# A change to a kernel

A Trainium2 kernel in raw Bass. Each change is traced through the code before it is run; then its result is given, and at the end why.

## The inputs

From the reference program:

~~~python
D_MODEL = 2048
BATCH = 1
SEQ = 256
DEPTH = 1
RET_QK_DIM = 128
RET_V_DIM = 256
RET_HEADS = D_MODEL // RET_V_DIM
RET_QK_WIDTH = RET_HEADS * RET_QK_DIM
RET_WIDTH = RET_HEADS * RET_V_DIM
CHUNK = 128
DIFF_HEAD_DIM = 128
DIFF_V_DIM = 2 * DIFF_HEAD_DIM
DIFF_HEADS = D_MODEL // DIFF_V_DIM
DIFF_QK_WIDTH = DIFF_HEADS * 2 * DIFF_HEAD_DIM
DIFF_WIDTH = DIFF_HEADS * DIFF_V_DIM
Q_BLOCK = 128
ROPE_THETA = 10000.0
NORM_EPS = 1e-6
SUBLN_EPS = 1e-5
SPLIT_SIZES = (RET_QK_WIDTH, RET_QK_WIDTH, RET_WIDTH, RET_WIDTH,
               DIFF_QK_WIDTH, DIFF_QK_WIDTH, DIFF_WIDTH, DIFF_WIDTH,
               D_MODEL, D_MODEL)
SPLIT_POINTS = tuple(int(v) for v in np.cumsum(SPLIT_SIZES)[:-1])
IN_WIDTH = int(sum(SPLIT_SIZES))
kernel_name = 'hybrid_retention_diffattn_gated_block'
_drawn_inputs = setup_inputs
def setup_inputs(seed: int = 0) -> dict:
    key = jax.random.key(seed)
    ks = jax.random.split(key, 12)
    f32 = jnp.float32
    x = jax.random.normal(ks[0], (BATCH, SEQ, D_MODEL), f32)
    norm_w = 1.0 + 0.02 * jax.random.normal(ks[1], (DEPTH, D_MODEL), f32)
    w_in = jax.random.normal(ks[2], (DEPTH, D_MODEL, IN_WIDTH), f32) * D_MODEL ** -0.5
    w_ret_up = jax.random.normal(ks[3], (DEPTH, RET_WIDTH, D_MODEL), f32) * RET_WIDTH ** -0.5
    w_diff_up = jax.random.normal(ks[4], (DEPTH, DIFF_WIDTH, D_MODEL), f32) * DIFF_WIDTH ** -0.5
    w_out = jax.random.normal(ks[5], (DEPTH, D_MODEL, D_MODEL), f32) * D_MODEL ** -0.5
    lambda_q1 = 0.1 * jax.random.normal(ks[6], (DEPTH, DIFF_HEAD_DIM), f32)
    lambda_k1 = 0.1 * jax.random.normal(ks[7], (DEPTH, DIFF_HEAD_DIM), f32)
    lambda_q2 = 0.1 * jax.random.normal(ks[8], (DEPTH, DIFF_HEAD_DIM), f32)
    lambda_k2 = 0.1 * jax.random.normal(ks[9], (DEPTH, DIFF_HEAD_DIM), f32)
    subln_w = 1.0 + 0.02 * jax.random.normal(ks[10], (DEPTH, DIFF_V_DIM), f32)
    final_norm_w = 1.0 + 0.02 * jax.random.normal(ks[11], (D_MODEL,), f32)
    return {'x': x, 'norm_w': norm_w, 'w_in': w_in, 'w_ret_up': w_ret_up,
            'w_diff_up': w_diff_up, 'w_out': w_out, 'lambda_q1': lambda_q1,
            'lambda_k1': lambda_k1, 'lambda_q2': lambda_q2, 'lambda_k2': lambda_k2,
            'subln_w': subln_w, 'final_norm_w': final_norm_w}
def setup_inputs(seed=0):
    import zlib
    import numpy as np
    out = dict(_drawn_inputs(seed))
    spreads = {}
    factors = {'norm_w': 3.48,
     'lambda_q1': 30.988,
     'lambda_q2': 4.15,
     'lambda_k2': 5.648,
     'subln_w': 22.432,
     'final_norm_w': 8.457,
     'lambda_k1': 2.671}
    for name, (base, spread) in spreads.items():
        noise = np.random.default_rng([zlib.crc32(name.encode()), seed]).standard_normal(out[name].shape)
        drawn = base * np.exp(spread * noise) if base else spread * noise
        out[name] = jnp.asarray(drawn.astype(out[name].dtype))
    for name, factor in factors.items():
        out[name] = (out[name] * factor).astype(out[name].dtype)
    return out
~~~

## The kernel

This version passes the check below. Parts that the changes do not touch are left out, as marked.

~~~python
from contextlib import ExitStack
import numpy as np
import concourse.bass as bass
from concourse import mybir
P = 128
F32 = mybir.dt.float32
F32R = mybir.dt.float32r
ALU = mybir.AluOpType
ACT = mybir.ActivationFunctionType
AX_X = mybir.AxisListType.X
TOKENS, D = 256, 2048
BLOCKS = TOKENS // P
KT = D // P
COLS = 512
KU = 2
UNITS = KT // KU
RING = 4
AHEAD = 3
GROUPS_D = D // COLS
QK = 128
V = 256
HEADS = D // V
QT = COLS // QK
RQ, RK, RV, RZ = 0, 1024, 2048, 4096
DQ, DK, DV, DZ = 6144, 8192, 10240, 12288
G_RET, G_DIFF = 14336, 16384
LAM_INIT = 0.2
NORM_EPS, SUBLN_EPS = 1e-6, 1e-5
MOST_NEGATIVE = -3.4028234663852886e38
RET_ITS, RET_G = 2, 8
UP_ITS, UP_G = 2, 2
DIFF_ITS, DIFF_G = 4, 5
U_RET = 0
U_UP = U_RET + RET_ITS * RET_G * UNITS
U_DIFF = U_UP + UP_ITS * UP_G * UNITS
U_TAIL = U_DIFF + DIFF_ITS * DIFF_G * UNITS
U_OUT = U_TAIL + GROUPS_D * UNITS
U_END = U_OUT + GROUPS_D * UNITS
X_HALVES = 2
X_NORM_STEPS = 3
FIRST = UNITS - AHEAD
WARM_UPS = 20
# ... lines 43 to 55 left out
def ret_uses(it, j):
    return it * 4 + (1 + j)
def up_uses(it, j):
    return it + (9 + j)
def diff_uses_low(it, j):
    return it * 2 + (11 + j)
def diff_uses_high(it, j):
    return it * 4 + (9 + j)
def tail_uses_low(j):
    return 19 + j
def tail_banks(g):
    return 2 - 2 * (g % 2)
def tail_uses_high(j):
    return 25 + j
def diff_fills_67(it, j):
    return it * 3 + (9 + j)
def build(nc, x, x_t, norm_w, w_in, w_ret_up, w_diff_up, w_out, lambda_q1, lambda_k1, lambda_q2,
# ... lines 73 to 76 left out
    with ExitStack() as ctx:
        def sb(name, shape, dt=F32):
            return ctx.enter_context(nc.sbuf_tensor(name, shape, dt))
        def sem(name):
            return ctx.enter_context(nc.semaphore(name))
        raw = sb("raw", [P, RING, KU, COLS])
        w_hi = sb("w_hi", [P, RING, KU, COLS], F32R)
        w_lo = sb("w_lo", [P, RING, KU, COLS], F32R)
        xt_hi = sb("xt_hi", [P, KT, TOKENS], F32R)
        xt_lo = sb("xt_lo", [P, KT, TOKENS], F32R)
        ot_hi = sb("ot_hi", [P, KT, TOKENS], F32R)
        ot_lo = sb("ot_lo", [P, KT, TOKENS], F32R)
        mixed = sb("mixed", [P, BLOCKS, D])
        gate = sb("gate", [P, BLOCKS, D])
# ... lines 91 to 97 left out
        zs = sb("zs", [P, BLOCKS, 2 * COLS])
# ... lines 99 to 104 left out
        junk = sb("junk", [P, 2, COLS], mybir.dt.bfloat16)
# ... lines 106 to 114 left out
        x_ms = sb("x_ms", [P, BLOCKS])
        x_rstd = sb("x_rstd", [P, BLOCKS])
        minus_half = sb("minus_half", [P, 2])
        eps_sb = sb("eps_sb", [P, 4])
        warm = sb("warm", [P, 2])
        ss = sb("ss", [P, 2, 2])
        ms = sb("ms", [P, 2, 2])
        rstd = sb("rstd", [P, 2, 2])
        row_max = sb("row_max", [P, 2, 4])
        neg_max = sb("neg_max", [P, 2, 4])
        row_sum = sb("row_sum", [P, 2, 4])
        inv_sum = sb("inv_sum", [P, 2, 4])
        h_ss = sb("h_ss", [P, BLOCKS, GROUPS_D])
        h_sum = sb("h_sum", [P, BLOCKS])
        h_ms = sb("h_ms", [P, BLOCKS])
        h_rstd = sb("h_rstd", [P, BLOCKS])
        xt_raw = mixed[:, :, :].rearrange("p b n -> p (b n)").rearrange("p (k t) -> p k t", k=KT)
        bank = [ctx.enter_context(nc.psum_tensor(f"bank{b}", [P, COLS], F32)) for b in range(8)]
        xt_landed = [sem(f"xt_landed{j}") for j in range(UNITS)]
        norm_w_landed = sem("norm_w_landed")
        x_landed = sem("x_landed")
        rope_landed = [sem("ret_rope_landed"), sem("diff_rope_landed")]
        decay_landed = sem("decay_landed")
        lambda_landed = sem("lambda_landed")
        tables_landed = sem("tables_landed")
        half_landed = sem("half_landed")
        half_hi_ready = sem("half_hi_ready")
        raw_landed = [sem(f"raw_landed{s}") for s in range(RING)]
        hi_ready = sem("hi_ready")
        units_split = sem("units_split")
        units_done = sem("units_done")
        filled = [sem(f"filled{b}") for b in range(8)]
# ... lines 147 to 163 left out
        squares_done = sem("squares_done")
        ms_ready = sem("ms_ready")
        rstd_ready = sem("rstd_ready")
        ot_hi_ready = sem("ot_hi_ready")
        scores_seen = sem("scores_seen")
        neg_max_ready = sem("neg_max_ready")
        exp_done = sem("exp_done")
        comb_step = sem("comb_step")
        attn_ready = sem("attn_ready")
        mixed_ready = sem("mixed_ready")
        mt_hi_ready = sem("mt_hi_ready")
        x_again = sem("x_again")
        h_ready = sem("h_ready")
        h_squared = sem("h_squared")
        h_weighted = sem("h_weighted")
        h_norm_step = sem("h_norm_step")
        y_even = sem("y_even")
        y_odd = sem("y_odd")
        stored = sem("stored")
        def scores_t(m):
            return probs[:, m * 3 * P:(m + 1) * 3 * P]
        def attn_of(a):
            return v_sb[:, a, COLS:COLS + 3 * P]
        def attn_t(a):
            return zs[:, a, COLS:COLS + 3 * P]
        def load_x_t(eng, j, pairs):
            ks = slice(KU * j, KU * (j + pairs))
            eng.dma_start(xt_raw[:, ks, :], x_t[:, ks, :]).then_inc(xt_landed[j], 16)
        def load_rope(eng, kinds, landed):
            eng.dma_start(rope_sb[:, kinds, :, :], rope[kinds].rearrange("s (b p) c -> p s b c", p=P)) \
               .then_inc(landed, 16)
        block = ctx.enter_context(nc.Block())
        @block.sync
        def _(sp):
            def load_unit(w, n, u, col):
                s = u % RING
                sp.wait_ge(units_split, 2 * (n + 1))
                if n == 0:
                    sp.dma_start(raw[:, s, 0, :], w[:, 0, col:col + COLS]).then_inc(half_landed, 16)
                    sp.dma_start(raw[:, s, 1:KU, :], w[:, 1:KU, col:col + COLS]).then_inc(raw_landed[s], 16)
                else:
                    sp.dma_start(raw[:, s, :, :], w[:, u * KU:(u + 1) * KU, col:col + COLS]) \
                      .then_inc(raw_landed[s], 16)
            for g, (name, col) in enumerate(weight_groups()):
                for u in range(UNITS):
                    n = g * UNITS + u
                    if n in (2, 3):
                        load_x_t(sp, n, 1)
                    if n in (4, 5):
                        load_x_t(sp, 2 * n - 4, 2)
                    load_unit(weight[name], n, u, col)
                    if n in (7, 8):
                        b = n - 7
                        sp.dma_start(gate[:, b, :], x[b * P:(b + 1) * P, :]).then_inc(x_landed, 16)
                    if n == 9:
                        load_rope(sp, slice(0, 1), rope_landed[0])
                    if n == 33:
                        load_rope(sp, slice(1, 3), rope_landed[1])
                    if n == 14:
                        sp.dma_start(decay_sb[:], decay).then_inc(decay_landed, 16)
                    if n == 34:
                        sp.dma_start(sub08[:, :], subln_w.broadcast_to([P, V])).then_inc(tables_landed, 16)
                        sp.dma_start(causal_sb[:], causal).then_inc(tables_landed, 16)
                    if n == 35:
                        sp.dma_start(lam_a[0:1, :], lambda_q1).then_inc(lambda_landed, 16)
                        sp.dma_start(lam_a[1:2, :], lambda_q2).then_inc(lambda_landed, 16)
                        sp.dma_start(lam_b[0:1, :], lambda_k1).then_inc(lambda_landed, 16)
                        sp.dma_start(lam_b[1:2, :], lambda_k2).then_inc(lambda_landed, 16)
            for b in range(BLOCKS):
                for i in range(GROUPS_D // 2):
                    for y_ready in (y_even, y_odd):
                        c = 2 * i + (y_ready is y_odd)
                        sp.wait_ge(y_ready, b * (GROUPS_D // 2) + i + 1)
                        cols = slice(c * COLS, (c + 1) * COLS)
                        sp.dma_start(out[b * P:(b + 1) * P, cols], mixed[:, b, cols]).then_inc(stored, 16)
            sp.wait_ge(stored, 16 * BLOCKS * GROUPS_D)
        @block.gpsimd
        def _(pool):
            pool.memset(ident[:], 0.0).then_inc(ident_ready, 1)
            pool.memset(minus_half[:], -0.5).then_inc(pool_consts_ready, 1)
            pool.memset(eps_sb[:, 0:2], NORM_EPS).then_inc(pool_consts_ready, 1)
            pool.memset(eps_sb[:, 2:4], SUBLN_EPS).then_inc(pool_consts_ready, 1)
            pool.wait_ge(pool_consts_ready, 3)
            pool.wait_ge(ident_ready, 1)
            pool.affine_select(out=ident[:], in_=ident[:], compare_op=ALU.not_equal, fill=1.0, base=0,
                               pattern=[[-1, P]], channel_multiplier=1).then_inc(ident_ready, 1)
            pool.wait_ge(x_squared, BLOCKS)
            pool.tensor_tensor(x_sum[:, :], x_part[:, 0, :], x_part[:, 1, :], ALU.add).then_inc(x_norm_step, 1)
            pool.wait_ge(x_norm_step, 1)
            pool.tensor_scalar(x_ms[:, :], x_sum[:, :], 1.0 / D, NORM_EPS, ALU.mult, ALU.add) \
                .then_inc(x_norm_step, 1)
            pool.wait_ge(x_norm_step, 2)
            pool.tensor_tensor(x_rstd[:, :], x_ms[:, :], minus_half[:, :], ALU.pow).then_inc(x_norm_step, 1)
            pool.wait_ge(x_norm_step, X_NORM_STEPS)
            for kinds, landed in ((slice(0, 1), rope_landed[0]), (slice(1, 3), rope_landed[1])):
                pool.wait_ge(landed, 16)
                for b in range(BLOCKS):
                    pool.tensor_scalar(rope_sb[:, kinds, b, :], rope_sb[:, kinds, b, :], x_rstd[:, b:b + 1], 1.0,
                                       ALU.mult, ALU.mult).then_inc(rope_ready, 1)
            def head_rstd(count, m, eps):
                pool.wait_ge(squares_done, count + 1)
                pool.tensor_tensor(ms[:, m % 2, :], ss[:, m % 2, :], eps, ALU.add) \
                    .then_inc(ms_ready, 1)
                pool.wait_ge(ms_ready, count + 1)
                pool.tensor_tensor(rstd[:, m % 2, :], ms[:, m % 2, :], minus_half[:, :], ALU.pow) \
                    .then_inc(rstd_ready, 1)
            for it in range(RET_ITS):
                for m in range(4):
                    head_rstd(it * 4 + m, m, eps_sb[:, 0:2])
            for it in range(DIFF_ITS):
                pool.wait_ge(sub_ready, 1)
                for b in range(BLOCKS):
                    pool.wait_ge(drained[b], diff_uses_low(it, 0) + 1)
                    z = zs[:, b, 0:COLS].rearrange("p (a e) -> p a e", a=2)
                    pool.tensor_tensor(z, z, sub08[:, :].unsqueeze(1).broadcast_to([P, 2, V]), ALU.mult) \
                        .then_inc(z_weighted, 1)
                for a in range(2):
                    head_rstd(it * 2 + (HEADS + a), a, eps_sb[:, 2:4])
            pool.wait_ge(x_again, 32)
            for j in range(GROUPS_D - 1):
                cols = slice(j * COLS, (j + 1) * COLS)
                for b in range(BLOCKS):
                    pool.wait_ge(h_ready, 2 * j + b + 1)
                    pool.tensor_tensor(mixed[:, b, cols], gate[:, b, cols], zs[:, :, :].rearrange("p b n -> p (b n)")[:, cols],
                                       ALU.mult).then_inc(h_weighted, 1)
            for b in range(BLOCKS):
                pool.wait_ge(h_norm_step, 3 * b + 2)
                pool.tensor_tensor(h_rstd[:, b:b + 1], h_ms[:, b:b + 1], minus_half[:, 0:1], ALU.pow) \
                    .then_inc(h_norm_step, 1)
        @block.scalar
        def _(act):
            act.dma_start(xt_raw[:, 0, :], x_t[:, 0, :]).then_inc(xt_landed[0], 16)
            act.dma_start(norm_col[:, :], norm_w).then_inc(norm_w_landed, 16)
            act.dma_start(xt_raw[:, 1:KU, :], x_t[:, 1:KU, :]).then_inc(xt_landed[0], 16)
            load_x_t(act, 1, 1)
            act.wait_ge(pool_consts_ready, 3)
            act.activation(warm[:, :], minus_half[:, :], ACT.Sigmoid)
            def split_hi(n, u):
                s = u % RING
                act.wait_ge(units_done, n + 1)
                act.wait_ge(raw_landed[s], (n - s) * 4 + 16)
                act.activation(w_hi[:, s, :, :], raw[:, s, :, :], ACT.Copy).then_inc(hi_ready, 1)
            def group_done(n_last):
                act.wait_ge(units_done, n_last + (RING + 1))
            def read_qk(dst, b, fills):
                act.wait_ge(filled[4 + b], fills + 1)
                act.activation(dst[:, :, b * P:(b + 1) * P],
                               bank[4 + b][:, :].rearrange("p (m t) -> p m t", m=QT), ACT.Copy) \
                   .then_inc(drained[4 + b], 1)
            def sigmoid_z(n_last, banks, half):
                group_done(n_last)
                for b in range(BLOCKS):
                    act.activation(zs[:, b, half * COLS:(half + 1) * COLS], bank[banks + b][:, :], ACT.Sigmoid,
                                   scale=x_rstd[:, b:b + 1]) \
                       .then_inc(z_sigmoid, 1)
            def read_v(n_last, banks, half):
                group_done(n_last)
                for b in range(BLOCKS):
                    act.activation(v_sb[:, b, half * COLS:(half + 1) * COLS], bank[banks + b][:, :], ACT.Copy,
                                   scale=x_rstd[:, b:b + 1]) \
                       .then_inc(drained[banks + b], 1)
            def sigmoid_gate(n_last, banks, dst, col):
                group_done(n_last)
                for b in range(BLOCKS):
                    act.activation(dst[:, b, col:col + COLS], bank[banks + b][:, :], ACT.Sigmoid,
                                   scale=x_rstd[:, b:b + 1]) \
                       .then_inc(drained[banks + b], 1)
            def squares(m, fills):
                act.wait_ge(filled[6 + m % 2], fills + 1)
                for b in range(BLOCKS):
                    last = act.activation(junk[:, m % 2, b * V:(b + 1) * V], bank[6 + m % 2][:, b * V:(b + 1) * V], ACT.Square,
                                          scale=V ** -0.5, accum_out=ss[:, m % 2, b:b + 1])
                last.then_inc(squares_done, 1)
            def read_ot_hi(m, head, fills):
                act.wait_ge(filled[4 + m % 2], fills + 1)
                act.activation(ot_hi[:, head * 2:head * 2 + 2, :],
                               bank[4 + m % 2][:, :].rearrange("p (k t) -> p k t", k=2), ACT.Copy) \
                   .then_inc(ot_hi_ready, 1)
            def xt_hi_tile(k):
                act.activation(xt_hi[:, k, :], xt_raw[:, k, :], ACT.Copy, scale=norm_col[:, k:k + 1]) \
                   .then_inc(xt_hi_ready, 1)
            def square_x(b):
                act.wait_ge(x_landed, 16 * (b + 1))
                for h in range(X_HALVES):
                    part = gate[:, b, h * (D // X_HALVES):(h + 1) * (D // X_HALVES)]
                    last = act.activation(part, part, ACT.Square, accum_out=x_part[:, h, b:b + 1])
                last.then_inc(x_squared, 1)
            act.wait_ge(half_landed, 16)
            act.activation(w_hi[:, 0, 0, :], raw[:, 0, 0, :], ACT.Copy).then_inc(half_hi_ready, 1)
            act.wait_ge(norm_w_landed, 16)
            act.wait_ge(xt_landed[0], 32)
# ... lines 355 to 400 left out
            for it in range(DIFF_ITS):
                n0 = it * (DIFF_G * UNITS) + U_DIFF
                for s in range(FIRST, FIRST + DIFF_G * UNITS):
# ... lines 404 to 411 left out
                    if s in (24, 26):
                        a = (s - 24) // 2
                        act.wait_ge(neg_max_ready, it * 2 + (a + 1))
                        for j, (c0, c1) in enumerate(((0, 256), (256, 512), (512, 640), (640, 768))):
                            p = probs[:, a * 6 * P + c0:a * 6 * P + c1]
                            last = act.activation(p, p, ACT.Exp, bias=neg_max[:, a, j:j + 1],
                                                  accum_out=row_sum[:, a, j:j + 1])
                        last.then_inc(exp_done, 1)
                    if s == 27:
                        sigmoid_z(n0 + 23, 0, 0)
                    if s in (30, 32):
                        a = (s - 30) // 2
                        act.wait_ge(filled[4 + a], diff_uses_high(it, 2) + 1)
                        act.activation(attn_t(a), bank[4 + a][:, 0:3 * P], ACT.Copy).then_inc(drained[4 + a], 1)
                    if s == 32:
                        read_v(n0 + 31, 2, 0)
# ... lines 428 to 431 left out
            def read_mt_hi(j, half):
                act.wait_ge(filled[4 + half], tail_uses_high(j) + 1)
                k = 4 * j + 2 * half
                act.activation(xt_hi[:, k:k + 2, :], bank[4 + half][:, :].rearrange("p (k t) -> p k t", k=2),
                               ACT.Copy).then_inc(mt_hi_ready, 1)
            def square_h(j, b):
                act.wait_ge(h_ready, 2 * j + b + 1)
                if j or b:
                    act.wait_ge(h_squared, 2 * j + b)
                act.activation(junk[:, b, :], gate[:, b, j * COLS:(j + 1) * COLS], ACT.Square,
                               accum_out=h_ss[:, b, j:j + 1]).then_inc(h_squared, 1)
            for s in range(FIRST, 2 * GROUPS_D * UNITS):
                if U_TAIL + s + AHEAD < U_END:
                    split_hi(U_TAIL + s + AHEAD, (s + AHEAD) % UNITS)
                g, u = s // UNITS, s % UNITS
                if 1 <= g <= GROUPS_D and u == 2:
                    read_mt_hi(g - 1, 0)
                    read_mt_hi(g - 1, 1)
                if g == GROUPS_D and u == 5:
                    act.wait_ge(mixed_ready, 2 * GROUPS_D)
                    act.dma_start(gate[:, :, :], x.rearrange("(b p) n -> p b n", p=P)).then_inc(x_again, 16)
                    act.dma_start(zs[:, :, :].rearrange("p b n -> p (b n)"), final_norm_w.rearrange("(a n) -> a n", a=1).broadcast_to([P, D])) \
                       .then_inc(x_again, 16)
                if g > GROUPS_D and u == 1:
                    for b in range(BLOCKS):
                        square_h(g - GROUPS_D - 1, b)
            for b in range(BLOCKS):
                square_h(GROUPS_D - 1, b)
                act.wait_ge(h_weighted, 2 * (GROUPS_D - 1) + b + 1)
                act.wait_ge(h_norm_step, 3 * b + 3)
                for c in (1, 3):
                    y = mixed[:, b, c * COLS:(c + 1) * COLS]
                    act.activation(y, y, ACT.Copy, scale=h_rstd[:, b:b + 1]).then_inc(y_odd, 1)
        @block.vector
        def _(dve):
            dve.sem_inc(units_split, 2 * RING)
            for b in range(8):
                dve.sem_inc(drained[b], 1)
            def split_lo(n, u):
                s = u % RING
                dve.wait_ge(hi_ready, n + 1)
                dve.tensor_tensor(w_lo[:, s, :, :], raw[:, s, :, :], w_hi[:, s, :, :].bitcast(F32), ALU.subtract) \
                   .then_inc(units_split, 2)
            def group_done(n_last):
                dve.wait_ge(units_done, n_last + (RING + 1))
            def rotate(kind, r, banks, uses, b, first=False):
                if not first:
                    dve.wait_ge(rot_ready, r)
# ... lines 480 to 486 left out
                dve.tensor_tensor(rot_sin[:, :].rearrange("p (m s d) -> p m s d", s=2, d=64),
                                  src[:, :].rearrange("p (m s d) -> p m s d", s=2, d=64)[:, :, ::-1, :],
                                  sin, ALU.mult).then_inc(drained[banks + b], 1)
                dve.wait_ge(rot_parts, r + 1)
                dve.wait_ge(drained[banks + b], uses + 1)
                dve.tensor_tensor(rot[:, b, :], rot_cos[:, :], rot_sin[:, :], ALU.add).then_inc(rot_ready, 1)
            def gate_z(count, banks, half):
                for b in range(BLOCKS):
                    z = zs[:, b, half * COLS:(half + 1) * COLS]
                    dve.wait_ge(z_sigmoid, count + (b + 1))
                    dve.scalar_tensor_tensor(out=z, in0=z, scalar=x_rstd[:, b:b + 1], in1=bank[banks + b][:, :],
                                             op0=ALU.mult, op1=ALU.mult).then_inc(drained[banks + b], 1)
            def norm_head(m, head, zcol):
                src = bank[6 + m % 2]
                dve.wait_ge(rstd_ready, head + 1)
                for b in range(BLOCKS):
                    last = dve.scalar_tensor_tensor(
                        out=normed[:, m % 2, b, :], in0=src[:, b * V:(b + 1) * V],
                        scalar=rstd[:, m % 2, b:b + 1], in1=zs[:, b, zcol:zcol + V],
                        op0=ALU.mult, op1=ALU.mult)
                last.then_inc(drained[6 + m % 2], 1)
            def read_ot_lo(m, head, count):
                dve.wait_ge(ot_hi_ready, count + 1)
                dve.tensor_tensor(ot_lo[:, head * 2:head * 2 + 2, :],
                                  bank[4 + m % 2][:, :].rearrange("p (k t) -> p k t", k=2),
                                  ot_hi[:, head * 2:head * 2 + 2, :].bitcast(F32), ALU.subtract) \
                   .then_inc(drained[4 + m % 2], 1)
# ... lines 514 to 516 left out
            def xt_lo_tile(k):
                dve.wait_ge(xt_hi_ready, k + 1)
                dve.scalar_tensor_tensor(out=xt_lo[:, k, :], in0=xt_raw[:, k, :], scalar=norm_col[:, k:k + 1],
                                         in1=xt_hi[:, k, :].bitcast(F32), op0=ALU.mult, op1=ALU.subtract) \
                   .then_inc(xt_lo_ready, 1)
            dve.wait_ge(half_hi_ready, 1)
            dve.tensor_tensor(w_lo[:, 0, 0, :], raw[:, 0, 0, :], w_hi[:, 0, 0, :].bitcast(F32), ALU.subtract) \
               .then_inc(units_split, 1)
            for k in range(KU):
                xt_lo_tile(k)
            dve.wait_ge(hi_ready, 1)
            dve.tensor_tensor(w_lo[:, 0, 1:KU, :], raw[:, 0, 1:KU, :], w_hi[:, 0, 1:KU, :].bitcast(F32), ALU.subtract) \
               .then_inc(units_split, 1)
            for j in range(1, UNITS):
                for k in range(KU * j, KU * (j + 1)):
# ... lines 532 to 574 left out
            def merge_ret(n_last, banks, col):
                group_done(n_last)
                for b in range(BLOCKS):
                    part = mixed[:, b, col:col + COLS]
                    dve.tensor_tensor(part, part, bank[banks + b][:, :], ALU.mult).then_inc(drained[banks + b], 1)
# ... lines 580 to 589 left out
            for it in range(DIFF_ITS):
                n0 = it * (DIFF_G * UNITS) + U_DIFF
                for s in range(FIRST, FIRST + DIFF_G * UNITS):
# ... lines 593 to 604 left out
                    if s in (23, 25):
                        a = (s - 23) // 2
                        for src, keys, c0, j0 in ((6, 2 * P, 0, 0), (7, P, 4 * P, 2)):
                            dve.wait_ge(filled[src], diff_fills_67(it, a) + 1)
                            dve.sem_inc(scores_seen, 1)
                            for c in range(2):
                                p0 = a * 6 * P + c0 + c * keys
                                last = dve.tensor_tensor_reduce(
                                    out=probs[:, p0:p0 + keys], in0=bank[src][:, c * keys:(c + 1) * keys],
                                    in1=causal_sb[:, 2 * P - keys:2 * P], scale=1.0, scalar=MOST_NEGATIVE,
                                    op0=ALU.add, op1=ALU.max, accum_out=row_max[:, a, j0 + c:j0 + c + 1])
                            last.then_inc(drained[src], 1)
                        dve.wait_ge(drained[6], diff_uses_high(it, a + 1) + 1)
                        dve.wait_ge(drained[7], diff_uses_high(it, a + 1) + 1)
                        dve.tensor_scalar(neg_max[:, a, :], row_max[:, a, :], -1.0, None, ALU.mult) \
                           .then_inc(neg_max_ready, 1)
                    if s in (26, 28):
# ... lines 622 to 630 left out
                        dve.tensor_scalar(attn_of(a)[:, 2 * P:3 * P], p[:, 4 * P:5 * P], inv_sum[:, a, 2:3], None,
                                          ALU.mult).then_inc(comb_step, 1)
                        dve.wait_ge(comb_step, step + 3)
                        dve.scalar_tensor_tensor(out=attn_of(a)[:, 0:2 * P], in0=p[:, 2 * P:4 * P],
                                                 scalar=inv_sum[:, a, 1:2], in1=attn_of(a)[:, 0:2 * P],
                                                 op0=ALU.mult, op1=ALU.add)
                        dve.scalar_tensor_tensor(out=attn_of(a)[:, 2 * P:3 * P], in0=p[:, 5 * P:6 * P],
                                                 scalar=inv_sum[:, a, 3:4], in1=attn_of(a)[:, 2 * P:3 * P],
                                                 op0=ALU.mult, op1=ALU.add).then_inc(attn_ready, 1)
                    if s == 29:
                        gate_z(it * 2 + 4 * RET_ITS, 0, 0)
# ... lines 642 to 644 left out
                        norm_head(s - 36, it * 2 + (HEADS + s - 36), (s - 36) * V)
            def merge_diff(j):
                group_done(U_TAIL + (j + 1) * UNITS - 1)
                cols = slice(j * COLS, (j + 1) * COLS)
                banks = tail_banks(j)
                for b in range(BLOCKS):
                    dve.tensor_tensor(gate[:, b, cols], gate[:, b, cols], bank[banks + b][:, :], ALU.mult) \
                       .then_inc(drained[banks + b], 1)
                for b in range(BLOCKS):
                    dve.wait_ge(drained[banks + b], tail_uses_low(j // 2) + 1)
                    dve.tensor_tensor(mixed[:, b, cols], mixed[:, b, cols], gate[:, b, cols], ALU.add) \
                       .then_inc(mixed_ready, 1)
            def read_mt_lo(j, half):
                dve.wait_ge(mt_hi_ready, 2 * j + half + 1)
                k = 4 * j + 2 * half
                dve.tensor_tensor(xt_lo[:, k:k + 2, :], bank[4 + half][:, :].rearrange("p (k t) -> p k t", k=2),
                                  xt_hi[:, k:k + 2, :].bitcast(F32), ALU.subtract).then_inc(drained[4 + half], 1)
            def add_residual(j, b):
                cols = slice(j * COLS, (j + 1) * COLS)
                bk = tail_banks(j) + b
                dve.tensor_tensor(gate[:, b, cols], gate[:, b, cols], bank[bk][:, :], ALU.add).then_inc(h_ready, 1)
                dve.wait_ge(h_ready, 2 * j + b + 1)
                dve.sem_inc(drained[bk], 1)
            for s in range(FIRST, 2 * GROUPS_D * UNITS):
                if U_TAIL + s + AHEAD < U_END:
                    split_lo(U_TAIL + s + AHEAD, (s + AHEAD) % UNITS)
                g, u = s // UNITS, s % UNITS
                if 1 <= g <= GROUPS_D:
                    if u == 0:
                        merge_diff(g - 1)
                    if u == 2:
                        read_mt_lo(g - 1, 0)
                        read_mt_lo(g - 1, 1)
                if g > GROUPS_D and u == 0:
                    dve.wait_ge(x_again, 32)
                    group_done(U_TAIL + g * UNITS - 1)
                    for b in range(BLOCKS):
                        add_residual(g - GROUPS_D - 1, b)
            j = GROUPS_D - 1
            cols = slice(j * COLS, (j + 1) * COLS)
            final_w = zs[:, :, :].rearrange("p b n -> p (b n)")
            for b in range(BLOCKS):
                dve.wait_ge(filled[tail_banks(j) + b], 2)
                add_residual(j, b)
                if b == 0:
                    dve.wait_ge(h_weighted, 2 * j)
                dve.tensor_tensor(mixed[:, b, cols], gate[:, b, cols], final_w[:, cols], ALU.mult) \
                   .then_inc(h_weighted, 1)
                dve.wait_ge(h_squared, 2 * j + b + 1)
                dve.tensor_reduce(h_sum[:, b:b + 1], h_ss[:, b, :], AX_X, ALU.add).then_inc(h_norm_step, 1)
                dve.wait_ge(h_norm_step, 3 * b + 1)
                dve.tensor_scalar(h_ms[:, b:b + 1], h_sum[:, b:b + 1], 1.0 / D, NORM_EPS, ALU.mult, ALU.add) \
                   .then_inc(h_norm_step, 1)
                dve.wait_ge(h_norm_step, 3 * b + 3)
                for c in (0, 2):
                    y = mixed[:, b, c * COLS:(c + 1) * COLS]
                    dve.tensor_scalar(y, y, h_rstd[:, b:b + 1], None, ALU.mult).then_inc(y_even, 1)
        @block.tensor
        def _(pe):
            pe.sem_inc(units_done, RING)
            for b in range(8):
                pe.sem_inc(filled[b], 1)
            def start_group(banks, uses):
                for b in range(BLOCKS):
                    pe.wait_ge(drained[banks + b], uses)
            def unit(n, u, banks, left_hi, left_lo):
                for kk in range(KU):
                    if n < UNITS:
                        pe.wait_ge(xt_lo_ready, KU * n + kk + 1)
                    if kk == 0 or u == 0:
                        pe.wait_ge(units_split, 2 * n + (2 * RING + (1 if u == 0 and kk == 0 else 2)))
                    for b in range(BLOCKS):
                        mm = three_passes(u, kk, banks + b, b, left_hi, left_lo)
                mm.then_inc(units_done, 1)
            def three_passes(u, kk, bk, b, left_hi, left_lo):
                s, k = u % RING, u * KU + kk
                hi, lo = left_hi[:, k, b * P:(b + 1) * P], left_lo[:, k, b * P:(b + 1) * P]
                pe.matmul(bank[bk][:, :], hi, w_hi[:, s, kk, :], start=k == 0, stop=False)
                pe.matmul(bank[bk][:, :], hi, w_lo[:, s, kk, :], start=False, stop=False)
                return pe.matmul(bank[bk][:, :], lo, w_hi[:, s, kk, :], start=False, stop=k == KT - 1)
            def transpose_qk(b, r, uses):
                pe.wait_ge(rot_ready, r + 1)
                pe.wait_ge(drained[4 + b], uses)
                for m in range(QT):
                    mm = pe.transpose(bank[4 + b][:, m * P:(m + 1) * P], rot[:, b, m * P:(m + 1) * P], ident[:, :])
                mm.then_inc(filled[4 + b], 1)
            def transpose_head(m, normed_uses, uses):
                pe.wait_ge(drained[6 + m % 2], normed_uses)
                pe.wait_ge(drained[4 + m % 2], uses)
                for e in range(2):
                    for b in range(BLOCKS):
                        c = (2 * e + b) * P
                        mm = pe.transpose(bank[4 + m % 2][:, c:c + P], normed[:, m % 2, b, e * P:(e + 1) * P],
                                          ident[:, :])
                mm.then_inc(filled[4 + m % 2], 1)
            def weights_by_v(dst, v_col, q0k0, q1k0, q1k1):
                v0, v1 = v_sb[:, 0, v_col:v_col + V], v_sb[:, 1, v_col:v_col + V]
                pe.matmul(dst[:, 0:V], q0k0, v0, start=True, stop=True)
                pe.matmul(dst[:, V:2 * V], q1k0, v0, start=True, stop=False)
                return pe.matmul(dst[:, V:2 * V], q1k1, v1, start=False, stop=True)
# ... lines 745 to 747 left out
            for it in range(RET_ITS):
                n0 = it * (RET_G * UNITS) + U_RET
                for s in range(RET_G * UNITS):
# ... lines 751 to 758 left out
                    if s in (23, 24, 26, 27):
# ... lines 760 to 765 left out
                        pe.matmul(dst[:, 2 * P:3 * P], kT[:, m, P:2 * P], qT[:, m, P:2 * P], start=True, stop=True) \
                          .then_inc(filled[6 + m % 2], 1)
                    if s in (42, 43, 50, 51):
                        m = {42: 0, 43: 1, 50: 2, 51: 3}[s]
# ... lines 770 to 773 left out
                        weights_by_v(bank[6 + m % 2], m * V, st[:, 0:P], st[:, P:2 * P], st[:, 2 * P:3 * P]) \
                            .then_inc(filled[6 + m % 2], 1)
                    if s in (46, 47, 54, 55):
                        m = {46: 0, 47: 1, 54: 2, 55: 3}[s]
# ... lines 778 to 791 left out
            for it in range(DIFF_ITS):
                n0 = it * (DIFF_G * UNITS) + U_DIFF
                for s in range(DIFF_G * UNITS):
# ... lines 795 to 805 left out
                    if s in (22, 24):
# ... lines 807 to 810 left out
                        for c in range(2):
                            mm = pe.matmul(bank[6][:, c * 2 * P:(c + 1) * 2 * P], qT[:, 2 * a + c, P:2 * P],
                                           kT[:, 2 * a + c, :], start=True, stop=True)
                        mm.then_inc(filled[6], 1)
                        for c in range(2):
                            mm = pe.matmul(bank[7][:, c * P:(c + 1) * P], qT[:, 2 * a + c, 0:P],
                                           kT[:, 2 * a + c, 0:P], start=True, stop=True)
                        mm.then_inc(filled[7], 1)
                    if s in (28, 30):
                        a = (s - 28) // 2
                        pe.wait_ge(attn_ready, it * 2 + (a + 1))
                        pe.wait_ge(drained[4 + a], diff_uses_high(it, 2))
                        for i in range(3):
                            mm = pe.transpose(bank[4 + a][:, i * P:(i + 1) * P], attn_of(a)[:, i * P:(i + 1) * P],
                                              ident[:, :])
                        mm.then_inc(filled[4 + a], 1)
                    if s in (34, 35):
                        a = s - 34
# ... lines 829 to 833 left out
                        weights_by_v(bank[6 + a], a * V, at[:, 2 * P:3 * P], at[:, 0:P], at[:, P:2 * P]) \
                            .then_inc(filled[6 + a], 1)
                    if s in (38, 39):
                        a = s - 38
                        transpose_head(a, diff_uses_high(it, 4), diff_uses_high(it, 3))
            for s in range(2 * GROUPS_D * UNITS - RING):
# ... lines 840 to 852 left out
                    unit(U_TAIL + s, u, banks, xt_hi, xt_lo)
                if 1 <= g <= GROUPS_D and u == 1:
                    j = g - 1
                    for half in range(2):
                        pe.wait_ge(mixed_ready, 2 * j + 2)
                        pe.wait_ge(drained[4 + half], tail_uses_high(j))
                        for kk in range(2):
                            for b in range(BLOCKS):
                                c, k = (2 * kk + b) * P, j * COLS + (2 * half + kk) * P
                                mm = pe.transpose(bank[4 + half][:, c:c + P], mixed[:, b, k:k + P], ident[:, :])
                        mm.then_inc(filled[4 + half], 1)
            for b in range(BLOCKS):
                for u in range(UNITS - RING, UNITS):
                    if b == 0:
                        pe.wait_ge(units_split, 2 * (U_END - UNITS + u + (RING + 1)))
                    for kk in range(KU):
                        mm = three_passes(u, kk, tail_banks(GROUPS_D - 1) + b, b, xt_hi, xt_lo)
                mm.then_inc(filled[tail_banks(GROUPS_D - 1) + b], 1)
def xt_chunk(j):
    return j if j < 4 else j - j % 2
def shape_constants():
    f = np.float32
    pos = np.arange(TOKENS, dtype=f)
    half = QK // 2
    inv_ret = np.exp(f(-np.log(10000.0)) * np.linspace(0.0, 1.0, half, dtype=f)).astype(f)
    inv_rope = (f(10000.0) ** (-np.arange(0, QK, 2, dtype=f) / f(QK))).astype(f)
    rope = np.empty((3, TOKENS, 3 * half), f)
    for i, (inv, scale) in enumerate(((inv_ret, 1.0), (inv_rope, QK ** -0.5), (inv_rope, 1.0))):
        angle = (pos[:, None] * inv[None, :]).astype(f).astype(np.float64)
        rope[i] = np.concatenate([np.cos(angle), -np.sin(angle), np.sin(angle)], axis=1) * scale
    log_gamma = np.log1p(-np.exp2(-5.0 - np.arange(HEADS)))
    rel = np.arange(TOKENS)[None, :] - np.arange(P)[:, None]
    decay = np.where(rel[:, None, :] >= 0, np.exp(log_gamma[None, :, None] * np.maximum(rel, 0)[:, None, :]), 0.0)
    decay = (decay * QK ** -0.5).astype(f)
    causal = np.zeros((P, TOKENS), f)
    causal[:, P:] = np.where(np.arange(P)[None, :] <= np.arange(P)[:, None], 0.0, MOST_NEGATIVE)
    return {"rope": rope, "decay": decay, "causal": causal}
_INS = ["x", "x_t", "norm_w", "w_in", "w_ret_up", "w_diff_up", "w_out", "lambda_q1", "lambda_k1", "lambda_q2",
        "lambda_k2", "subln_w", "final_norm_w"]
def kernel(**inputs):
# ... lines 893 to 905 left out
    args = [nc.dram_tensor(f"{n}_dram", a.shape, mybir.dt.from_np(a.dtype), kind="ExternalInput").ap()
            for n, a in arrays.items()]
    out = nc.dram_tensor("out_dram", (TOKENS, D), F32, kind="ExternalOutput").ap()
# ... lines 909 to 912 left out
~~~

## The check

Each version is built for the chip and then run in the instruction-level simulator with its race detector on. The run must end, and the outputs must be finite and agree with the reference within bounds. A version can fail by a data race, a semaphore race, a deadlock, NaN or inf, wrong values, a read of memory that it has not written, or a refusal by the build. The simulator fills memory that was never written with NaN and refuses most reads of bytes that still belong to an earlier tile.

## Change 1, to the kernel above

~~~diff
--- before.py
+++ after.py
@@ -125,8 +125,8 @@
         row_sum = sb("row_sum", [P, 2, 4])
         inv_sum = sb("inv_sum", [P, 2, 4])
         h_ss = sb("h_ss", [P, BLOCKS, GROUPS_D])
+        h_part = sb("h_part", [P, BLOCKS])
         h_sum = sb("h_sum", [P, BLOCKS])
-        h_ms = sb("h_ms", [P, BLOCKS])
         h_rstd = sb("h_rstd", [P, BLOCKS])
         xt_raw = mixed[:, :, :].rearrange("p b n -> p (b n)").rearrange("p (k t) -> p k t", k=KT)
         bank = [ctx.enter_context(nc.psum_tensor(f"bank{b}", [P, COLS], F32)) for b in range(8)]
@@ -173,10 +173,12 @@
         mixed_ready = sem("mixed_ready")
         mt_hi_ready = sem("mt_hi_ready")
         x_again = sem("x_again")
+        final_w_ready = sem("final_w_ready")
         h_ready = sem("h_ready")
         h_squared = sem("h_squared")
         h_weighted = sem("h_weighted")
         h_norm_step = sem("h_norm_step")
+        h_summed = sem("h_summed")
         y_even = sem("y_even")
         y_odd = sem("y_odd")
         stored = sem("stored")
@@ -231,11 +233,9 @@
                         sp.dma_start(lam_b[1:2, :], lambda_k2).then_inc(lambda_landed, 16)
             for b in range(BLOCKS):
                 for i in range(GROUPS_D // 2):
-                    for y_ready in (y_even, y_odd):
-                        c = 2 * i + (y_ready is y_odd)
-                        sp.wait_ge(y_ready, b * (GROUPS_D // 2) + i + 1)
-                        cols = slice(c * COLS, (c + 1) * COLS)
-                        sp.dma_start(out[b * P:(b + 1) * P, cols], mixed[:, b, cols]).then_inc(stored, 16)
+                    cols = slice(2 * i * COLS, (2 * i + 1) * COLS)
+                    sp.wait_ge(y_even, b * (GROUPS_D // 2) + i + 1)
+                    sp.dma_start(out[b * P:(b + 1) * P, cols], mixed[:, b, cols]).then_inc(stored, 16)
             sp.wait_ge(stored, 16 * BLOCKS * GROUPS_D)
         @block.gpsimd
         def _(pool):
@@ -279,7 +279,7 @@
                         .then_inc(z_weighted, 1)
                 for a in range(2):
                     head_rstd(it * 2 + (HEADS + a), a, eps_sb[:, 2:4])
-            pool.wait_ge(x_again, 32)
+            pool.wait_ge(final_w_ready, 1)
             for j in range(GROUPS_D - 1):
                 cols = slice(j * COLS, (j + 1) * COLS)
                 for b in range(BLOCKS):
@@ -287,8 +287,8 @@
                     pool.tensor_tensor(mixed[:, b, cols], gate[:, b, cols], zs[:, :, :].rearrange("p b n -> p (b n)")[:, cols],
                                        ALU.mult).then_inc(h_weighted, 1)
             for b in range(BLOCKS):
-                pool.wait_ge(h_norm_step, 3 * b + 2)
-                pool.tensor_tensor(h_rstd[:, b:b + 1], h_ms[:, b:b + 1], minus_half[:, 0:1], ALU.pow) \
+                pool.wait_ge(h_summed, b + 1)
+                pool.tensor_tensor(h_rstd[:, b:b + 1], h_sum[:, b:b + 1], minus_half[:, 0:1], ALU.pow) \
                     .then_inc(h_norm_step, 1)
         @block.scalar
         def _(act):
@@ -459,9 +459,12 @@
                 square_h(GROUPS_D - 1, b)
                 act.wait_ge(h_weighted, 2 * (GROUPS_D - 1) + b + 1)
                 act.wait_ge(h_norm_step, 3 * b + 3)
-                for c in (1, 3):
-                    y = mixed[:, b, c * COLS:(c + 1) * COLS]
-                    act.activation(y, y, ACT.Copy, scale=h_rstd[:, b:b + 1]).then_inc(y_odd, 1)
+                for i, c in enumerate((1, 3)):
+                    cols = slice(c * COLS, (c + 1) * COLS)
+                    act.activation(mixed[:, b, cols], mixed[:, b, cols], ACT.Copy, scale=h_rstd[:, b:b + 1]) \
+                       .then_inc(y_odd, 1)
+                    act.wait_ge(y_odd, 2 * b + i + 1)
+                    act.dma_start(out[b * P:(b + 1) * P, cols], mixed[:, b, cols]).then_inc(stored, 16)
         @block.vector
         def _(dve):
             dve.sem_inc(units_split, 2 * RING)
@@ -654,6 +657,7 @@
                     dve.wait_ge(drained[banks + b], tail_uses_low(j // 2) + 1)
                     dve.tensor_tensor(mixed[:, b, cols], mixed[:, b, cols], gate[:, b, cols], ALU.add) \
                        .then_inc(mixed_ready, 1)
+            final_w = zs[:, :, :].rearrange("p b n -> p (b n)")
             def read_mt_lo(j, half):
                 dve.wait_ge(mt_hi_ready, 2 * j + half + 1)
                 k = 4 * j + 2 * half
@@ -676,25 +680,31 @@
                         read_mt_lo(g - 1, 0)
                         read_mt_lo(g - 1, 1)
                 if g > GROUPS_D and u == 0:
-                    dve.wait_ge(x_again, 32)
+                    if g == GROUPS_D + 1:
+                        dve.wait_ge(x_again, 32)
+                        dve.tensor_scalar(final_w, final_w, D ** 0.5, None, ALU.mult).then_inc(final_w_ready, 1)
                     group_done(U_TAIL + g * UNITS - 1)
                     for b in range(BLOCKS):
                         add_residual(g - GROUPS_D - 1, b)
-            j = GROUPS_D - 1
-            cols = slice(j * COLS, (j + 1) * COLS)
-            final_w = zs[:, :, :].rearrange("p b n -> p (b n)")
             for b in range(BLOCKS):
-                dve.wait_ge(filled[tail_banks(j) + b], 2)
-                add_residual(j, b)
+                bk = tail_banks(GROUPS_D - 1) + b
+                dve.wait_ge(h_squared, 2 * (GROUPS_D - 2) + b + 1)
+                dve.tensor_scalar(h_part[:, b:b + 1], h_ss[:, b, 0:1], h_ss[:, b, 1:2], D * NORM_EPS, ALU.add, ALU.add) \
+                   .then_inc(h_norm_step, 1)
+                dve.wait_ge(h_norm_step, 3 * b + 1)
+                dve.tensor_tensor(h_part[:, b:b + 1], h_part[:, b:b + 1], h_ss[:, b, 2:3], ALU.add) \
+                   .then_inc(h_norm_step, 1)
+                dve.wait_ge(filled[bk], 2)
+                add_residual(GROUPS_D - 1, b)
                 if b == 0:
-                    dve.wait_ge(h_weighted, 2 * j)
+                    dve.wait_ge(h_weighted, 2 * (GROUPS_D - 1))
+                cols = slice((GROUPS_D - 1) * COLS, GROUPS_D * COLS)
                 dve.tensor_tensor(mixed[:, b, cols], gate[:, b, cols], final_w[:, cols], ALU.mult) \
                    .then_inc(h_weighted, 1)
-                dve.wait_ge(h_squared, 2 * j + b + 1)
-                dve.tensor_reduce(h_sum[:, b:b + 1], h_ss[:, b, :], AX_X, ALU.add).then_inc(h_norm_step, 1)
-                dve.wait_ge(h_norm_step, 3 * b + 1)
-                dve.tensor_scalar(h_ms[:, b:b + 1], h_sum[:, b:b + 1], 1.0 / D, NORM_EPS, ALU.mult, ALU.add) \
-                   .then_inc(h_norm_step, 1)
+                dve.wait_ge(h_squared, 2 * (GROUPS_D - 1) + b + 1)
+                dve.wait_ge(h_norm_step, 3 * b + 2)
+                dve.tensor_scalar(h_sum[:, b:b + 1], h_ss[:, b, 3:4], h_part[:, b:b + 1], None, ALU.add) \
+                   .then_inc(h_summed, 1)
                 dve.wait_ge(h_norm_step, 3 * b + 3)
                 for c in (0, 2):
                     y = mixed[:, b, c * COLS:(c + 1) * COLS]
~~~

### Trace

1. The hunks, in order.
 - Allocation: `h_part` [P, 2] replaces `h_ms` [P, 2].
 - Semaphores: `final_w_ready` and `h_summed` are new.
 - Sync tail: it stores only column groups 0 and 2, on `y_even`.
 - Pool: it waits for `final_w_ready` instead of `x_again`. Its pow reads `h_sum` after `h_summed`, instead of `h_ms` after `h_norm_step`.
 - Scalar tail: it scales groups 1 and 3, waits on `y_odd`, and issues their stores itself.
 - Vector: the definition of `final_w` moves up. At `g == GROUPS_D + 1` it waits for `x_again` and multiplies `final_w` by `D ** 0.5`.
 - Vector tail: the reduce and the mean are replaced by three small adds through `h_part` and `h_sum`.

2. Names and space. `h_part` takes as many bytes as the removed `h_ms`, and no printed line after the diff still names `h_ms`. `final_w` is bound before both uses. The tail no longer binds `j` and `cols` ahead of its loop. It writes `GROUPS_D - 1` in full and binds `cols` before the multiply that uses it. Nothing is left unbound.

3. Arithmetic. Before: h·w·(S/D + eps)^-0.5. After: the weight carries sqrt(D), and the pow acts on S + D·eps. Since (S/D + eps)^-0.5 = sqrt(D)·(S + D·eps)^-0.5, the two are equal. S is formed as ss0 + ss1 + `D * NORM_EPS`, then + ss2, then + ss3. Each of the four columns enters once. All `final_w` readers must see the scaled weight: Pool for groups 0 to 2, Vector for group 3. Step 4 checks that.

4. The weight scaling. `UNITS` is 16 / 2 = 8 and `GROUPS_D` is 4, so the loop runs s = 5 to 63. `g == 5, u == 0` occurs once, at s = 40. There Vector waits for `x_again` at 32, which both loads (x into `gate`, the weight into `zs`) must complete to reach. The write to all 2048 columns of `zs` increments `final_w_ready` on completion. Pool waits for 1, so it reads scaled bytes.
 Is the later Vector read of `final_w[:, cols]` ordered behind Vector's own write? The Trainium skill's Vector engine page says that back-to-back order alone does not make a read after write safe. Here `dve.wait_ge(h_weighted, 2 * (GROUPS_D - 1))` needs 6 Pool increments, all made after Pool's wait on `final_w_ready`. The chain is closed for b = 0, and b = 1 follows it.

5. The removed `x_again` waits. Vector waited at g = 5, 6 and 7, and now only at 5. The semaphore never decreases and Vector runs its stream in order, so g = 6, 7 and the tail remain behind the load. Pool also reads `gate`. It waits for `h_ready` at 2j + b + 1, whose increments come from `add_residual`, after Vector's wait. Pool's write to `mixed` needs the transposes of the same columns to be finished. The `h_ready` chain runs through `group_done(U_TAIL + 5*8 - 1)`, whose units the tensor queue issues after the transposes of g = 4. Matmuls complete in program order, so that is closed too.

6. The first add. Scalar's squares run j = 0, 1, 2 at g = 5, 6, 7, two blocks each, and every one waits for the preceding `h_squared` value. So counts 1 to 6 name exact squares. Vector at b = 0 waits for 2·2 + 0 + 1 = 5, which is j = 2, b = 0; columns 0, 1 and 2 of block 0 are written. At b = 1 it waits for 6, and block 1 is complete through column 2. Could Scalar write `h_ss` at that time? At b = 0 it may write block 1 column 2 or block 0 column 3, which are different 4-byte words. The operands are a [P, 1] fp32 tensor, a [P, 1] fp32 pointer scalar and an immediate, the form that Vector scalars allow; all lie in the same partitions.

7. `h_norm_step` by hand. For b = 0: the first add makes 1, Vector waits for 1, and the in-place add of `h_ss[:, b, 2:3]` makes 2. After `h_squared` reaches 7, `dve.wait_ge(h_norm_step, 2)` passes and `h_sum` is written, so `h_summed` = 1. Pool's pow makes 3. Vector waits for 3.
 For b = 1: 4, wait 4, 5, wait 5, `h_summed` = 2, Pool makes 6, Vector waits for 6.
 Can Vector's b = 1 increment meet Scalar's wait for 3? No: Vector passes 3 itself before it adds 4. Can Pool's increment arrive before Vector's second? No: `h_summed` is raised after Vector has seen 2. Each value has one possible maker. Both read-after-write pairs on `h_part`, and Pool's read of `h_sum`, have a wait on the writer.

8. A cycle in the tail? Vector b = 0 needs `h_squared` 5. That needs `square_h(2, 0)`, which needs `h_ready` 5 from `add_residual(2, 0)` at g = 7, already issued by Vector. Next come `filled[bk]` at 2 from the tensor tail, then `h_ready` 7, which releases Scalar's `square_h(3, 0)` and makes `h_squared` 7. Vector's multiply for `h_weighted` 7 comes before its wait on that square. Scalar then waits for `h_weighted` 7 and `h_norm_step` 3, both reachable. For b = 1, Vector's wait for `h_squared` 8 needs Scalar to leave its b = 0 part. Scalar there needs only its own `y_odd` increments and 3 on `h_norm_step`. It does not wait for its stores, so no loop forms.

9. The stores. Scalar's b = 0 activations make `y_odd` 1 and 2, those of b = 1 make 3 and 4; the waits are 2b + i + 1 = 1, 2, 3, 4. Each store is therefore issued after its activation has completed, not merely after it in the queue. Sync waits for `y_even` at 1, 2, 3, 4 against Vector's four writes. Sync issues four stores and Scalar four, giving 8·16 = 128, and `16 * BLOCKS * GROUPS_D` = 128. Two queues share `stored`. The Trainium skill's DMA page warns that intermediate values on a shared semaphore name no transfer, but the only wait is for the full total, which needs every increment. The output ranges are disjoint and cover groups 0 to 3 of both blocks.

10. Other accesses. The `zs` scaling follows the load that replaced its old contents, and that load is still issued after `mixed_ready` 8. `h_part` and `h_sum` are written before they are read. `mixed` odd groups have no later writer while the Scalar stores read them. PSUM accesses and the release of `drained[bk]` in `add_residual` are unaltered.

11. Weighing. No fault remains. The riskiest new access is the in-place scaling of `final_w`, read by two engines; `pool.wait_ge(final_w_ready, 1)` closes it for Pool, and `dve.wait_ge(h_weighted, 2 * (GROUPS_D - 1))` closes it for Vector. The forecast is that the version passes.

Verdict before the run: it passes the check (chance of passing: 93 in 100).

### Result

The version passed the check. It also gave the right result on a Trainium2 chip.

## Why change 1 passed

A near version failed with a data race:

~~~text
PsumBankConflict: PSUM bank conflict (core 0): DVE READ(bank0) and the earlier PE WRITE(bank0) both use PSUM bank 0, partitions 0-31, and nothing orders them: the earlier instruction is PE instruction #4921 and engine DVE is only synchronized with PE instructions through #4917.
Prior Instruction I-9609 :  PE Matmult out=[dt.float32@bank0_set+256:[[512, 128], [1, 256]]] in=[dt.float32r@w_hi_set+3840:[[4096, 128], [1, 256]], dt.float32r@xt_hi_set+3840:[[4096, 128], [1, 128]]] start_tensor_calc=False stop_tensor_calc=False tile_size=(128, 128) tile_position=(0, 0) 
[cut]
~~~

From that version to this one (the hunks that bear on the fault; 4 others are left out):

~~~diff
--- before.py
+++ after.py
@@ -698,15 +692,11 @@
                 dve.tensor_scalar(h_part[:, b:b + 1], h_ss[:, b, 0:1], h_ss[:, b, 1:2], D * NORM_EPS, ALU.add, ALU.add) \
                    .then_inc(h_norm_step, 1)
-                for i in range(2):
-                    c0 = (GROUPS_D - 1) * COLS + i * V
-                    h = gate[:, b, c0:c0 + V]
-                    dve.wait_ge(filled[bk], 2 + i)
-                    dve.tensor_tensor(h, h, bank[bk][:, i * V:(i + 1) * V], ALU.add).then_inc(h_last, 1)
                 dve.wait_ge(h_norm_step, 3 * b + 1)
                 dve.tensor_tensor(h_part[:, b:b + 1], h_part[:, b:b + 1], h_ss[:, b, 2:3], ALU.add) \
                    .then_inc(h_norm_step, 1)
+                dve.wait_ge(filled[bk], 2)
+                add_residual(GROUPS_D - 1, b)
                 if b == 0:
                     dve.wait_ge(h_weighted, 2 * (GROUPS_D - 1))
-                dve.wait_ge(h_last, 2 * b + 2)
                 cols = slice((GROUPS_D - 1) * COLS, GROUPS_D * COLS)
                 dve.tensor_tensor(mixed[:, b, cols], gate[:, b, cols], final_w[:, cols], ALU.mult) \
@@ -737,11 +727,10 @@
                         mm = three_passes(u, kk, banks + b, b, left_hi, left_lo)
                 mm.then_inc(units_done, 1)
-            def three_passes(u, kk, bk, b, left_hi, left_lo, cols=slice(0, COLS), last=True):
+            def three_passes(u, kk, bk, b, left_hi, left_lo):
                 s, k = u % RING, u * KU + kk
                 hi, lo = left_hi[:, k, b * P:(b + 1) * P], left_lo[:, k, b * P:(b + 1) * P]
-                pe.matmul(bank[bk][:, cols], hi, w_hi[:, s, kk, cols], start=k == 0, stop=False)
-                pe.matmul(bank[bk][:, cols], hi, w_lo[:, s, kk, cols], start=False, stop=False)
-                return pe.matmul(bank[bk][:, cols], lo, w_hi[:, s, kk, cols], start=False,
-                                 stop=last and k == KT - 1)
+                pe.matmul(bank[bk][:, :], hi, w_hi[:, s, kk, :], start=k == 0, stop=False)
+                pe.matmul(bank[bk][:, :], hi, w_lo[:, s, kk, :], start=False, stop=False)
+                return pe.matmul(bank[bk][:, :], lo, w_hi[:, s, kk, :], start=False, stop=k == KT - 1)
             def transpose_qk(b, r, uses):
                 pe.wait_ge(rot_ready, r + 1)
@@ -884,17 +873,10 @@
                         mm.then_inc(filled[4 + half], 1)
             for b in range(BLOCKS):
-                bk = tail_banks(GROUPS_D - 1) + b
-                for u in range(UNITS - RING, UNITS - 1):
+                for u in range(UNITS - RING, UNITS):
                     if b == 0:
                         pe.wait_ge(units_split, 2 * (U_END - UNITS + u + (RING + 1)))
                     for kk in range(KU):
-                        three_passes(u, kk, bk, b, xt_hi, xt_lo)
-                u = UNITS - 1
-                if b == 0:
-                    pe.wait_ge(units_split, 2 * (U_END - UNITS + u + (RING + 1)))
-                for i in range(2):
-                    for kk in range(KU):
-                        mm = three_passes(u, kk, bk, b, xt_hi, xt_lo, slice(i * V, (i + 1) * V), last=i == 1)
-                    mm.then_inc(filled[bk], 1)
+                        mm = three_passes(u, kk, tail_banks(GROUPS_D - 1) + b, b, xt_hi, xt_lo)
+                mm.then_inc(filled[tail_banks(GROUPS_D - 1) + b], 1)
 def xt_chunk(j):
     return j if j < 4 else j - j % 2
~~~

The easiest place to break is the last residual add, where Vector reads a PSUM bank that Tensor has just been filling. `tail_banks(GROUPS_D - 1)` is 0, so blocks 0 and 1 use banks 0 and 1. In the passing version `dve.wait_ge(filled[bk], 2)` stands before `add_residual(GROUPS_D - 1, b)`. Tensor raises `filled` from its starting 1 only on `mm`, the final pass of `UNITS - 1` over the whole bank, so no matmul on that bank is still running.

The near version raised `filled[bk]` after columns 0 to 255 and again after 256 to 511, and Vector waited for `2 + i`. The message fits the first half. Vector is ordered through #4917. #4921 writes at +256 with offset 3840 in both inputs: slot 3, kk 1, k 15, block 0. That is the fourth of the six matmuls of the second half, so #4917 ends the first half. The Vector read is likely the one of columns 0 to 255; its columns are not printed.

The rule is in the message, which goes by bank and partitions. The PSUM skill page agrees: a Tensor write and a Vector read in one bank and quadrant collide even at disjoint columns.

The scaled weight also holds, through `pool.wait_ge(final_w_ready, 1)` and Vector's wait for 6 on `h_weighted`.

The trace in hindsight. The forecast was right. Steps 4 and 7 decided it: the scaled weight reaches both readers, and each `h_norm_step` value has one maker.

Step 6 is false at "block 0 column 3": `square_h(3, 0)` waits for `h_ready` 7, which `add_residual` raises only after both `h_part` adds of block 0 are issued. Its "every one waits for the preceding" is also false: `if j or b` exempts the first, so five of six wait.

Step 5 is false at "whose units the tensor queue issues after the transposes of g = 4": the transposes come at u = 1, after that step's `unit` call, so the units of u = 0 and 1 are issued before them. The wait counts through u = 7, so the order holds. Step 8's "needs only" leaves out Scalar's wait for `h_weighted` 7, which the same step had already found reachable.

Step 10 passed over the bank order as unaltered. That is true of the accesses, but the whole-bank `filled` wait that protects them was named only in step 8, for deadlock.

The result and the chip run bear out the rescaled norm and the two store queues. Step 5's order in the tensor tail rests in part on left-out lines 840 to 852, where that loop's `g` and `u` are set.

To carry over. When an accumulation's tail is split so that Vector may read one half early, check the semaphore against the last matmul on the whole bank and quadrant, not against the columns read.
